# A change to a kernel

A Trainium2 kernel in raw Bass. Each change is traced through the code before it is run; then its result is given, and at the end why.

## The inputs

From the reference program:

~~~python
D_MODEL = 2048
BATCH = 1
SEQ = 256
DEPTH = 1
D_MIX = D_MODEL
D_LRU = D_MIX // 2
D_RWKV = D_MIX - D_LRU
LRU_HEADS = 8
LRU_HEAD_DIM = D_LRU // LRU_HEADS
CONV_WIDTH = 4
LRU_C = 8.0
RWKV_HEAD_DIM = 64
RWKV_HEADS = D_RWKV // RWKV_HEAD_DIM
DECAY_LORA = 64
AAA_LORA = 64
GATE_LORA = 160
RWKV_COLS = 3 * D_RWKV + DECAY_LORA + AAA_LORA + GATE_LORA
IN_COLS = 2 * D_LRU + RWKV_COLS
PEER_HEADS = 8
PEER_NKEYS = 128
PEER_EXPERTS = PEER_NKEYS * PEER_NKEYS
PEER_DQ = 256
PEER_DHALF = PEER_DQ // 2
PEER_TOPK = 16
PEER_BLOCK = 128
NORM_EPS = 1e-6
GN_EPS = 64e-5
kernel_name = "hybrid_rglru_rwkv7_peer"
~~~

The reference program's inputs, by name, type and shape:

~~~text
x: float32 [1, 256, 2048]
norm1_g: float32 [1, 2048]
w_in: float32 [1, 2048, 5408]
conv_w: float32 [1, 4, 1024]
conv_b: float32 [1, 1024]
lru_wa: float32 [1, 8, 128, 128]
lru_ba: float32 [1, 1024]
lru_wi: float32 [1, 8, 128, 128]
lru_bi: float32 [1, 1024]
lru_lambda: float32 [1, 1024]
rwkv_mu: float32 [1, 3360]
rwkv_w0: float32 [1, 1024]
rwkv_w2: float32 [1, 64, 1024]
rwkv_a0: float32 [1, 1024]
rwkv_a2: float32 [1, 64, 1024]
rwkv_g2: float32 [1, 160, 1024]
rwkv_k_k: float32 [1, 1024]
rwkv_k_a: float32 [1, 1024]
rwkv_r_k: float32 [1, 16, 64]
rwkv_lnx_w: float32 [1, 1024]
rwkv_lnx_b: float32 [1, 1024]
w_out: float32 [1, 2048, 2048]
norm2_g: float32 [1, 2048]
peer_wq: float32 [1, 2048, 2048]
peer_keys: float32 [1, 8, 2, 128, 128]
peer_u: float32 [1, 16384, 2048]
peer_v: float32 [1, 16384, 2048]
normf_g: float32 [2048]
~~~

## The kernel

This version passes the check below. Parts that the changes do not touch are left out, as marked.

~~~python
from contextlib import ExitStack
import numpy as np
import concourse.bass as bass
from concourse import mybir
F32 = mybir.dt.float32
F32R = mybir.dt.float32r
U32 = mybir.dt.uint32
BF16 = mybir.dt.bfloat16
ALU = mybir.AluOpType
ACT = mybir.ActivationFunctionType
AX_X = mybir.AxisListType.X
P = 128
SEQ = 256
NT2 = SEQ // P
D = 2048
KC = D // P
PIECE = 1024
# ... lines 18 to 21 left out
CHUNK = 64
# ... lines 23 to 30 left out
COLS = {}
# ... lines 32 to 38 left out
def w_in_order():
    def group(g):
        return [(kind, 2 * g + c) for kind in "rkv" for c in range(2)]
    lru = [(kind, c) for c in range(CT) for kind in ("xb", "gate")]
# ... lines 43 to 46 left out
ORDER = w_in_order()
# ... lines 48 to 55 left out
T_U = T_Q + N_Q
# ... lines 57 to 62 left out
U_FIRST = 65
DD = 1472
DS = D - DD
N_V_COLS = (PIECE, DD - PIECE)
V_CUTS = (0, 512, 1024, DD, D)
TOK4 = 4
LAST_TOKENS = (slice(0, 64), slice(64, SEQ))
N_TOK4 = SEQ // TOK4
S_LAG = 6
BC_TOK = 8
N_BC = SEQ // BC_TOK
N_GATHER = 6
V_RAWS, V_HIS = 4, 3
V_FIRST, V_EVERY = 10, 6
N_ONEJ, N_ONEI, N_ONEG = 4, 10, 4
N_FIRST, N_CAST = 4, 4
PICKS = HEADS * TOPK
SHIFTED = [t for t, (kind, _) in enumerate(ORDER) if kind in ("lora", "r", "k", "v")]
MU = {t: {"r": 0, "k": CT, "v": 2 * CT, "lora": 3 * CT}[ORDER[t][0]] + ORDER[t][1] for t in SHIFTED}
MARKS = [range(9, 18), range(18, 27), range(27, 36), range(36, N_IN)]
RWKV_JOBS = ["zw", "za", "gate", "ss", "kb", "bsum", "vt", "bt", "kt",
             "m1_0", "m1_1", "m0_0", "m0_1", "m3_0", "m3_1", ]
for _lv in range(1, 6):
# ... lines 86 to 109 stand in the diff
    names += [("x2", i, i) for i in range(8)]
    for t in range(N_Q):
        names.append(("tile", T_Q + t, (T_Q + t) % 2))
        names.append(("sub", t, 2 + t % 4))
    for t in range(N_U):
        names.append(("tile", T_U + t, t % NR))
    for i in range(3):
        names.append(("idx", i, NR + i))
    names += [("peer", i, i) for i in range(8)]
    uses, plan = [0] * 8, {}
    for name, i, bank in names:
        plan[name, i] = (bank, uses[bank])
        uses[bank] += 1
    return plan
PLAN = psum_plan()
def full_counts():
    counts, out = [0] * 8, {}
    for (name, i), (bank, _) in PLAN.items():
# ... lines 128 to 132 left out
def hybrid_layer_kernel(nc, a, out):
    ctx = ExitStack()
    with ctx:
        sems = {}
        def sem(name):
            if name not in sems:
                sems[name] = ctx.enter_context(nc.semaphore(name))
            return sems[name]
# ... lines 141 to 143 left out
        def place(name, shape, dt=F32):
            size = 4 * int(np.prod(shape[1:]))
            t = at(name, shape, dt, base[0])
            base[0] += (size + 31) // 32 * 32
            return t
        raw_at = base[0]
        raw = [place(f"raw{i}", [P, PIECE]) for i in range(NR)]
        lo = [at(f"lo{i}", [P, PIECE], F32R, raw_at + 4 * PIECE * i) for i in range(NR)]
        hi = [place(f"hi{i}", [P, PIECE], F32R) for i in range(NR)]
        hT_at = base[0]
        hT = place("hT", [P, 2, KC, SEQ], F32R)
        hT_hi, hT_lo = hT[:, 0], hT[:, 1]
        cols_at = base[0]
        cols = place("cols", [P, NCOL])
        ident = place("ident", [P, P])
        iota = place("iota", [P, P])
        scal = place("scal", [P, 64])
# ... lines 161 to 163 left out
        diag = [at(f"diag{i}", [P, P], F32, idx_at + o) for i, o in enumerate((448, 2080))]
        mshift_at = base[0]
        mshift = [place(f"mshift{i}", [P, 1 + SEQ]) for i in range(2)]
# ... lines 167 to 171 left out
        def ar(name, first, shape, dt=F32):
            assert first + int(np.prod(shape[1:])) * (2 if dt == BF16 else 4) // 4 <= ARENA_F, name
            return at(name, shape, dt, ARENA + 4 * first)
        Zq = ar("Zq", 0, [P, N_QUAD, SEQ, 4])
        f = [0]
        def nx(name, shape, dt=F32):
            t = ar(name, f[0], shape, dt)
            f[0] += int(np.prod(shape[1:]))
            return t
        blk_t = nx("blk", [P, P])
        blk = blk_t[:, :]
        masks = nx("masks", [P, N_MASK - 1, CHUNK])
        mU, m0, m0T = masks[:, 0:2], masks[:, 2], masks[:, 3]
        idc = nx("idc", [P, CHUNK])
        idcb = nx("idcb", [P, CHUNK], BF16)
        d0scan = nx("d0scan", [P, 8 * 65])
        wa2 = nx("wa2", [P, D_LRU])
        g2 = nx("g2", [P, 2, D_LRU])
        wai = nx("wai", [P, 2, CT, P])
        xc = nx("xc", [P, CT, SEQ])
        gate = nx("gate", [P, CT, SEQ])
        yR_hi = nx("yR_hi", [P, CT, SEQ], F32R)
        yR_lo = nx("yR_lo", [P, CT, SEQ], F32R)
        rkv = [nx(f"rkv{i}", [P, 3, 2, SEQ]) for i in range(2)]
        lora = nx("lora", [P, 3, SEQ])
        group_at = f[0]
        w65 = nx("w65", [P, 8, 65])
        aT = nx("aT", [P, 2, SEQ])
        inv_at = f[0]
        iP = nx("iP", [P, 2, SEQ])
        kk = nx("kk", [P, 2, SEQ])
        k2 = nx("k2", [P, 2, SEQ])
        bb = nx("bb", [P, 2, SEQ])
        sq = nx("sq", [P, 2, SEQ])
        gT = nx("gT", [P, 2, SEQ])
        P65 = nx("P65", [P, 8, 65])
        ARt = nx("ARt", [P, 2, 2, SEQ])
        ym_at = f[0]
        bt = nx("bt", [P, 2, SEQ])
        kt = nx("kt", [P, 2, SEQ])
        rk = nx("rk", [P, 2, SEQ])
        bon = nx("bon", [P, 2, SEQ])
        Vt = nx("Vt", [P, 2, NT2, P])
        Bt = nx("Bt", [P, 2, NT2, P])
# ... lines 216 to 222 stand in the diff
        Tm, TT = TmTT[:, 0], TmTT[:, 1]
# ... lines 224 to 230 stand in the diff
        x_sb = ar("x_sb", group_at, [P, NT2, D])
        x_sq = ar("x_sq", group_at + 4096, [P, NT2, D])
        yL_hi = ar("yL_hi", group_at, [P, CT, SEQ], F32R)
        yL_lo = ar("yL_lo", group_at + 2048, [P, CT, SEQ], F32R)
        lr = ar("lr", group_at + 4096, [P, CT, SEQ])
        li = ar("li", group_at + 6144, [P, CT, SEQ])
        la = ar("la", group_at + 8192, [P, CT, SEQ])
        lt = ar("lt", group_at + 10240, [P, CT, SEQ])
        x2 = ar("x2", 0, [P, NT2, D])
        x2_sq = ar("x2_sq", 4096, [P, 8, 512])
        keysT = ar("keysT", 20480, [P, 2 * HEADS, NKEY])
        TK = TOPK_TILE * SEQ
        qT = [ar(f"qT{i}", TK + i * SEQ, [P, SEQ]) for i in range(2)]
        tk_s = ar("tk_s", TK + 512, [P, P])
        tk_cand = ar("tk_cand", TK + 640, [P, TOPK, TOPK])
        tk_cand2 = ar("tk_cand2", TK + 896, [P, TOPK * TOPK])
# ... lines 247 to 266 left out
        oneG = [at(f"oneG{i}", [P, TOK4, P], F32, raw_at + o)
                for i, o in enumerate((51200, 53248, 69632, 71680))]
# ... lines 269 to 286 left out
        sums = ar("sums", 0, [P, NT2, DS])
# ... lines 288 to 291 left out
        ps = ctx.enter_context(nc.psum_tensor("ps", [P, 8, 512], F32))
# ... lines 293 to 322 left out
        def col(name, i=0, n=1):
            first = COLS[name][0] + i
# ... lines 325 to 334 left out
        def bank(name, i):
            return ps[:, PLAN[name, i][0]]
        def freed(name, i):
            return free[PLAN[name, i][0]]
        def wait_full(eng, name, i):
            b, n = PLAN[name, i]
            if name == "tile":
                eng.wait_ge(mm_done, 2 * i + 2)
            else:
                eng.wait_ge(full[b], FULLS[name, i])
# ... lines 345 to 348 left out
        def wait_read(eng, name, i):
            b, n = PLAN[name, i]
            eng.wait_ge(free[b], n + 1)
# ... lines 352 to 358 left out
        def dest(t):
            kind, c = ORDER[t]
# ... lines 361 to 364 left out
        def _(sync):
            xv = a["x"].rearrange("o (t p) d -> p (o t) d", p=P)
            for t in range(NT2):
                for q in range(2):
                    part = slice(PIECE * q, PIECE * q + PIECE)
                    sync.dma_start(x_sb[:, t, part], xv[:, t, part]).then_inc(sem(f"x_in{t}_{q}"), 16)
                if t == 0:
                    sync.dma_start(ident[:, :], a["consts"][:, 0:P]).then_inc(sem("ident_in"), 16)
# ... lines 373 to 434 left out
            for q in range(6):
# ... lines 436 to 440 left out
                first, end = V_CUTS[j], D if j == 3 else V_CUTS[j + 1] + (512 if j == 0 else 0)
                src = sums[:, t] if j == 3 else xg[:, :] if t and j == 0 else xr[:, t, first:end]
                sync.dma_start(outv[:, t, first:end], src).then_inc(sem("out_sent"), 16)
            sync.wait_ge(sem("out_sent"), 96)
        @block.gpsimd
        def _(pool):
# ... lines 447 to 453 left out
            pool.dma_start(blk, a["consts"][:, 2 * P:3 * P]).then_inc(sem("blk_in"), 16)
            for q in range(2):
                rows = slice(CHUNK * q, CHUNK * q + CHUNK)
                pool.dma_start(masks[rows, :, :], a["consts"][rows, 3 * P:m_end].rearrange(
                    "p (m q) -> p m q", q=P)[:, :, rows]).then_inc(sem(f"masks_in{q}"), 16)
# ... lines 459 to 525 left out
            for k in range(NT2 * PICKS):
                gather(k)
                if k >= 128 and k % 8 == 0 and k < 192:
                    q = (k - 128) // 8
                    pool.wait_ge(sem("alo_done"), 6 + q // 2)
                    t, part = q // 4, slice(q % 4 * (DD // 4), (q % 4 + 1) * (DD // 4))
                    pool.dma_start(xr[:, t, part], x2_dram[:, t * D:(t + 1) * D][:, part]).then_inc(
# ... lines 533 to 540 left out
        def _(act):
# ... lines 542 to 544 left out
            def hi_piece(n, it=0, step=2 * NR):
# ... lines 546 to 548 left out
                nc.scalar.activation(hi[n % NR][:, :], raw[n % NR][:, :], ACT.Copy).then_inc(hi_done, 1)
# ... lines 550 to 553 left out
            def squares(x, sq_out, cuts, wait_sum):
                for q, (t, j) in enumerate(SUM_ORDER):
                    wait_sum(q, t, j)
                    first, end = cuts[j], cuts[j + 1]
# ... lines 558 to 581 left out
            def result(t):
                kind, c = ORDER[t]
                wait_full(act, "tile", t)
                pb = bank("tile", t)[:, 0:SEQ]
                if kind == "xb":
                    if c:
                        act.wait_ge(sem("conv_done"), c)
                    nc.scalar.activation(xpad[:, 3:3 + SEQ], pb, ACT.Copy).then_inc(freed("tile", t), 1)
# ... lines 590 to 618 left out
            for g in range(GROUPS):
                marks = list(MARKS[g])
# ... lines 621 to 632 left out
                for c in range(2):
                    ins = nc.scalar.activation(
                        w65[:, 4 * c:4 * c + 4, 1:65],
                        bank("zw", g)[:, c * SEQ:(c + 1) * SEQ].rearrange("p (k t) -> p k t", t=CHUNK),
                        ACT.Tanh, scale=0.5, bias=hw0[:, 2 * g + c:2 * g + c + 1])
                ins.then_inc(freed("zw", g), 1)
# ... lines 639 to 642 left out
                ins.then_inc(freed("za", g), 1)
# ... lines 644 to 650 left out
                nc.scalar.activation(gT[:, :, :].rearrange("p c t -> p (c t)"), bank("gate", g),
                                     ACT.Copy).then_inc(freed("gate", g), 1)
                if 1 in ROOM[g]:
                    his(marks[0])
                act.wait_ge(sem("scan_done"), g + 1)
                nc.scalar.activation(iP[:, :, :].rearrange("p c (k t) -> p (c k) t", t=CHUNK),
                                     P65[:, :, 1:65], ACT.Exp, scale=0.5 * EXPM).then_inc(
                    sem("ip_done"), 1)
                act.wait_ge(sem("ip_done"), g + 1)
                nc.scalar.activation(P65[:, :, :], P65[:, :, :], ACT.Exp, scale=-0.5 * EXPM).then_inc(
                    sem("p_done"), 1)
                if 1 in ROOM[g]:
                    result(marks.pop(0) - 1)
                nc.scalar.activation(scal[:, 63:64], eps_c, ACT.Sqrt)
                wait_full(act, "ss", g)
                nc.scalar.activation(kn[:, :], bank("ss", g)[:, 0:8], ACT.Sqrt).then_inc(
                    freed("ss", g), 1)
                m(2)
                m(3)
                for name, dst in (("vt", Vt), ("bt", Bt), ("kt", Kt)):
                    wait_full(act, name, g)
                    nc.scalar.activation(dst[:, :, :, :].rearrange("p c k t -> p (c k t)"),
                                         bank(name, g), ACT.Copy).then_inc(freed(name, g), 1)
                m(4)
                for lv in range(1, 6):
                    for name, dst in (("t", Tm), ("tt", TT)):
                        for half in range(2):
                            job = f"{name}{lv}_{half}"
                            if (job, g) not in PLAN:
                                continue
                            wait_full(act, job, g)
                            nc.scalar.activation(
                                dst[:, 4 * half:4 * half + 4].rearrange("p a b -> p (a b)"),
# ... lines 684 to 693 stand in the diff
                        nc.scalar.activation(gsd[:, c // 2], gvar[:, c // 2], ACT.Sqrt, scale=1.0 / 64,
                                             bias=gneps_c).then_inc(sem("gsd_done"), 1)
                if g == GROUPS - 1:
                    result(N_IN - 1)
                act.wait_ge(sem("y_f32"), g + 1)
                nc.scalar.activation(yR_hi[:, 2 * g:2 * g + 2, :], yT[:, :, :], ACT.Copy).then_inc(
                    sem("yR_hi"), 1)
                assert not marks
            def hi_out(first, last):
                for n in range(first, last + 1):
                    hi_piece(2 * T_OUT + n)
            hi_out(2, 3)
            act.wait_ge(sem("yR_lo"), GROUPS)
            for c in range(CT):
                wait_full(act, "lru", c)
                nc.scalar.activation(lr[:, c], bank("lru", c)[:, 0:SEQ], ACT.Tanh, scale=0.5,
                                     bias=hba[:, c:c + 1])
                nc.scalar.activation(li[:, c], bank("lru", c)[:, SEQ:2 * SEQ], ACT.Tanh, scale=0.5,
                                     bias=hbi[:, c:c + 1]).then_inc(freed("lru", c), 1)
# ... lines 713 to 723 left out
            for h in range(2):
                act.wait_ge(sem("om_done"), h + 1)
                mine = lru_part(lt, h)
                nc.scalar.activation(mine, mine, ACT.Sqrt).then_inc(sem("om_root"), 1)
            hi_out(8, 11)
            for h in range(2):
                act.wait_ge(sem("yL_f32"), h + 1)
                nc.scalar.activation(lru_part(yL_hi, h), lru_part(lt, h), ACT.Copy).then_inc(
# ... lines 732 to 745 left out
            def scores_out(t):
                wait_full(act, "sub", t)
                nc.scalar.activation(sub[:, :, t, :], bank("sub", t)[:, 0:2 * P].rearrange(
                    "p (a b) -> p a b", a=2), ACT.Copy).then_inc(freed("sub", t), 1)
            for t in range(N_Q):
# ... lines 751 to 755 left out
                nc.scalar.activation(qT[t % 2][:, :], bank("tile", T_Q + t)[:, 0:SEQ], ACT.Copy).then_inc(
# ... lines 757 to 760 left out
            def scores_in(i, part=slice(0, SEQ)):
                wait_full(act, "tile", T_U + i)
                nc.scalar.activation(Zq[:, i // 4, part, i % 4], bank("tile", T_U + i)[:, part],
                                     ACT.Copy).then_inc(sem("z_in"), 1)
            for i in range(N_U):
# ... lines 766 to 782 left out
                if i == U_FIRST:
                    for q in range(3):
                        wait_full(act, "idx", q)
                        nc.scalar.activation(idxT[:, q], bank("idx", q)[:, 0:SEQ], ACT.Copy).then_inc(
                            freed("idx", q), 1)
            def v_hi(k):
# ... lines 789 to 792 left out
                nc.scalar.activation(vhi[i % V_HIS][:, cols_v], vraw[i % V_RAWS][:, cols_v],
                                     ACT.Copy).then_inc(hi_done, 1)
# ... lines 795 to 807 left out
            def gates_in(g):
                act.wait_ge(sem("gates_made"), g + 1)
                nc.scalar.activation(
                    Zq[:, :, TOK4 * g:TOK4 * g + TOK4, :].rearrange(
                        "p q t k -> p q (t k)").rearrange("p q (k t) -> p q k t", k=4),
                    gate_bank(g).rearrange("p (t q k) -> p q k t", t=TOK4, k=4), ACT.Copy).then_inc(
                    sem("gates_placed"), 1)
            def weights_turned(t):
                act.wait_ge(sem("wT_out"), t + 1)
                nc.scalar.activation(wT[:, t], sum_bank(t)[:, 0:P], ACT.Copy).then_inc(
# ... lines 818 to 840 left out
            def act_hi(q, part=slice(0, 4)):
                if q >= 2:
                    act.wait_ge(mm_done, 2 * T_V + 8 * (q - 1))
                nc.scalar.activation(
                    a_hi[q % 2][:, part, :].rearrange("p k (g t) -> p k g t", t=TOK4),
                    Zq[:, q].rearrange("p t k -> p (t k)").rearrange(
                        "p (g k t) -> p k g t", k=4, t=TOK4)[:, part], ACT.Copy).then_inc(
# ... lines 848 to 855 left out
            for k in range(2 * V_HIS, 2 * N_V):
                v_hi(k)
                done = k - 2 * V_HIS
# ... lines 859 to 878 left out
            for j in range(2):
                part = slice(512 * j, 512 * j + 512)
# ... lines 881 to 883 left out
        def _(dve):
            chain = [0]
            V = nc.vector
            def link(ins):
                chain[0] += 1
                ins.then_inc(sem("dve_chain"), 1)
                dve.wait_ge(sem("dve_chain"), chain[0])
# ... lines 891 to 893 left out
            def out_of(ins, name, i):
                ins.then_inc(freed(name, i), 1)
                wait_read(dve, name, i)
# ... lines 897 to 900 left out
            def ts(o, i, s1, s2, op0, op1=None):
                return V.tensor_scalar(o, i, s1, s2, op0, op1) if op1 is not None else \
                    V.tensor_scalar(o, i, s1, None, op0)
            def stt(o, i0, s, i1, op0, op1):
                return V.scalar_tensor_tensor(out=o, in0=i0, scalar=s, in1=i1, op0=op0, op1=op1)
            def diagonals(i):
                dve.wait_ge(sem("sd_done"), i)
                link(V.reciprocal(rs, sd))
                for t in range(NT2):
                    ts(diag[t][:, :], ident[:, :], rs[:, t:t + 1], None, ALU.mult).then_inc(
                        sem("diag_done"), 1)
            def sum_squares(i):
                dve.wait_ge(sem("squares_done"), 8 * i)
                V.tensor_reduce(ssq, ssq8.rearrange("p (t j) -> p t j", t=NT2), AX_X,
                                ALU.add).then_inc(sem("ssq_done"), 1)
            def turned_lo(job, gain):
                for j in range(8):
# ... lines 918 to 922 left out
                    ins.then_inc(freed(job, j), 1)
# ... lines 924 to 928 left out
            for t in range(NT2):
                dve.wait_ge(sem(f"x_in{t}_0"), 16)
# ... lines 931 to 934 left out
                V.tensor_tensor(ssq[:, t:t + 1], ssq8[:, 2 * t:2 * t + 1], ssq8[:, 2 * t + 1:2 * t + 2],
                                ALU.add).then_inc(sem("row_sum"), 1)
# ... lines 937 to 940 left out
                ts(diag[t][:, :], ident[:, :], rs[:, t:t + 1], None, ALU.mult).then_inc(
# ... lines 942 to 952 left out
            for q in range(2):
                rows = slice(CHUNK * q, CHUNK * q + CHUNK)
# ... lines 955 to 957 left out
            def result(t):
                kind, c = ORDER[t]
# ... lines 960 to 1000 left out
            def unit_rows(g, t):
                yd = y_tm[:, t].rearrange("p c (h i) -> p (c h) i", h=2)
# ... lines 1003 to 1010 left out
            for g in range(GROUPS):
                marks = list(MARKS[g])
# ... lines 1013 to 1043 left out
                out_of(ins, "kb", g)
                link(stt(bb[:, :, :], aT[:, :, :], 1.0, kk[:, :, :], ALU.add, ALU.mult))
                mark(V.tensor_tensor(bt[:, :, :], bb[:, :, :], iP[:, :, :], ALU.mult), "bk_done", g + 1)
                dve.wait_ge(sem("p_done"), g + 1)
                link(stt(ARt[:, 0].rearrange("p c (k t) -> p (c k) t", t=CHUNK),
                         kk[:, :, :].rearrange("p c (k t) -> p (c k) t", t=CHUNK), -2.0,
                         P65[:, :, 0:64], ALU.mult, ALU.mult))
                mark(V.tensor_tensor(ARt[:, 1].rearrange("p c (k t) -> p (c k) t", t=CHUNK),
                                     R.rearrange("p c (k t) -> p (c k) t", t=CHUNK),
                                     P65[:, :, 1:65], ALU.mult), "ar_done", g + 1)
                m(3)
                wait_full(dve, "bsum", g)
                out_of(V.tensor_tensor(bon[:, :, :].rearrange("p c t -> p (c t)"), bank("bsum", g),
                                       Vv.rearrange("p c t -> p (c t)"), ALU.mult), "bsum", g)
                def mask_b(mask, n):
                    return mask.unsqueeze(1).broadcast_to([P, n, CHUNK])
                def masked(job, dst):
                    return V.tensor_tensor(
                        dst, bank(job, g).rearrange("p (n w q) -> p n w q", n=4, w=2),
                        mU.unsqueeze(1).broadcast_to([P, 4, 2, CHUNK]), ALU.mult)
                for par in range(2):
                    mine = slice(4 * par, 4 * par + 4)
                    wait_full(dve, f"m1_{par}", g)
                    out_of(masked(f"m1_{par}", L1[:, mine]), f"m1_{par}", g)
                    wait_full(dve, f"m0_{par}", g)
                    out_of(V.tensor_tensor(
                        TT[:, mine, :], bank(f"m0_{par}", g)[:, 0:4 * CHUNK].rearrange(
                            "p (n q) -> p n q", n=4), mask_b(m0T, 4), ALU.mult), f"m0_{par}", g)
                    wait_full(dve, f"m3_{par}", g)
                    out_of(V.tensor_tensor(
                        Tm[:, mine, :], bank(f"m3_{par}", g)[:, 0:4 * CHUNK].rearrange(
                            "p (n q) -> p n q", n=4), mask_b(m0, 4), ALU.mult), f"m3_{par}", g)
                    both = TmTT[:, :, mine, :]
                    mark(V.tensor_tensor(both, both, idc[:, :].unsqueeze(1).unsqueeze(1).broadcast_to(
                        [P, 2, 4, CHUNK]), ALU.add), "first_inverse", 2 * g + par + 1)
                mid = marks.pop(0)
                for lv in range(1, 6):
                    for half in range(2):
                        job = f"y{lv}_{half}"
                        wait_full(dve, job, g)
                        out_of(V.tensor_tensor(Ym[:, 4 * half:4 * half + 4],
                                               bank(job, g)[:, 0:4 * CHUNK].rearrange(
                                                   "p (a q) -> p a q", a=4),
                                               mask_b(masks[:, 3 + lv], 4), ALU.mult), job, g)
                    if lv == 1:
                        for par in range(2):
                            wait_full(dve, f"m2_{par}", g)
                            out_of(masked(f"m2_{par}", L2[:, 4 * par:4 * par + 4]), f"m2_{par}", g)
                    elif lv < 4:
                        lo_piece(2 * mid + lv)
                    elif lv == 4:
# ... lines 1095 to 1122 stand in the diff
                    if c < 3:
                        m(6 + c)
                    if c == 2:
                        unit_rows(g, 0)
                los(marks[0])
                unit_rows(g, 1)
                dve.sem_inc(sem("y_rows_done"), 1)
                result(marks.pop(0) - 1)
                wait_full(dve, "yt", g)
                for c in range(2):
                    ins = ts(yT[:, c], bank("yt", g)[:, c * SEQ:(c + 1) * SEQ], cg("lnw", c),
                             cg("lnb", c), ALU.mult, ALU.add)
                out_of(ins, "yt", g)
                link(V.tensor_tensor(yT[:, :, :], yT[:, :, :], bon[:, :, :], ALU.add))
                mark(V.tensor_tensor(yT[:, :, :], yT[:, :, :], gT[:, :, :], ALU.mult), "y_f32", g + 1)
                dve.wait_ge(sem("yR_hi"), g + 1)
                mark(V.tensor_tensor(yR_lo[:, 2 * g:2 * g + 2, :], yT[:, :, :],
# ... lines 1140 to 1142 left out
            def lo_out(first, last):
                for n in range(first, last + 1):
                    lo_piece(2 * T_OUT + n)
            lo_out(2, 3)
            for h in range(2):
                wait_read(dve, "lru", LRU_HALF[h][-1])
                link(stt(lru_part(li, h), lru_part(li, h), 1.0, lru_part(xc, h), ALU.add, ALU.mult))
            lo_out(4, 5)
            for h in range(2):
                dve.wait_ge(sem("la_lt_done"), h + 1)
                link(V.tensor_tensor(lru_part(lr, h), lru_part(la, h), lru_part(la, h), ALU.mult))
                mark(stt(lru_part(lt, h), lru_part(lr, h), 1.0, lru_part(lt, h), ALU.add, ALU.mult),
# ... lines 1155 to 1158 left out
            for h in range(2):
                dve.wait_ge(sem("om_root"), h + 1)
                link(stt(lru_part(li, h), lru_part(li, h), 0.5, lru_part(lt, h), ALU.mult, ALU.mult))
                lo_out(8 + 2 * h, 8 + 2 * h)
                for c in LRU_HALF[h]:
                    link(V.tensor_tensor_scan(lr[:, c], la[:, c], li[:, c], 0.0, ALU.mult, ALU.add))
# ... lines 1165 to 1175 left out
            def add_rows(t, chunks):
                dve.wait_ge(mm_done, 2 * T_Q) if t else dve.wait_ge(sem("rows_out"), 1)
                for j in chunks:
                    xs = x2[:, t, j * 512:(j + 1) * 512]
                    V.tensor_tensor(xs, xs, bank("out", 4 * t + j), ALU.add).then_inc(
                        freed("out", 4 * t + j), 1)
            def norm_rows(t):
                dve.wait_ge(sem("squares_done"), 4 * t + 4)
                V.tensor_reduce(ssq[:, t:t + 1], ssq8[:, 4 * t:4 * t + 4], AX_X, ALU.add).then_inc(
# ... lines 1185 to 1187 left out
                ts(diag[t][:, :], ident[:, :], rs[:, t:t + 1], None, ALU.mult).then_inc(
# ... lines 1189 to 1194 left out
            def z_add(i, part=slice(0, SEQ), n=0):
                dve.wait_ge(sem("z_in"), i + n + 1)
                lo_part = slice(SEQ + part.start, SEQ + part.stop)
                V.tensor_tensor(Zq[:, i // 4, part, i % 4], bank("tile", T_U + i)[:, lo_part],
                                Zq[:, i // 4, part, i % 4], ALU.add).then_inc(freed("tile", T_U + i), 1)
# ... lines 1200 to 1246 left out
            steps.append(lambda: dve.sem_inc(sem("best_sub"), 1))
# ... lines 1248 to 1280 left out
            last = 2 * (T_U + U_FIRST) + 2
# ... lines 1282 to 1295 left out
            def one_hots(g):
                tok = slice(TOK4 * g, TOK4 * g + TOK4)
                for made, out_name, q, n in ((madeJ, "oneJ", 1, 3), (madeI, "oneI", 0, 2)):
                    if g >= n:
                        dve.wait_ge(sem(f"{out_name}_out{g % n}"), 16 * (g // n))
                    V.tensor_tensor(
                        made[g % n][:, :, :], idxT[:, q, tok].unsqueeze(2).broadcast_to([P, TOK4, P]),
                        iota[:, :].unsqueeze(1).broadcast_to([P, TOK4, P]), ALU.is_equal).then_inc(
# ... lines 1304 to 1323 left out
            def one_hot_jt(g):
# ... lines 1325 to 1331 left out
                ts(one_jt(g)[:, :, :], cast_tokens(g), p_number, None, ALU.is_equal).then_inc(
# ... lines 1333 to 1339 left out
            def summed(g):
                dve.wait_ge(sem("picks_chosen"), g + 1)
                V.tensor_reduce(wgt[:, TOK4 * g:TOK4 * g + TOK4],
                                pick_bank(g).rearrange("p (t i) -> p t i", t=TOK4), AX_X,
                                ALU.add).then_inc(sem("picks_summed"), 1)
# ... lines 1345 to 1348 left out
            for s in range(N_TOK4 + S_LAG):
# ... lines 1350 to 1353 left out
                if s % 2 == 0 and 4 <= s <= N_TOK4 + 2:
                    b = (s - 4) // 2
                    dve.wait_ge(sem("gelu_done"), b + 1)
                    part = slice(8 * b, 8 * b + 8)
                    V.tensor_tensor(wgt[:, part], wgt[:, part], idxT[:, 2, part], ALU.mult).then_inc(
# ... lines 1359 to 1387 left out
            for k in range(2 * V_HIS, 2 * N_V):
                v_lo(k)
                done = k - 2 * V_HIS
# ... lines 1391 to 1397 left out
            def add_dense(t, j):
                dve.wait_ge(mm_done, 2 * (T_V + N_V) - 1 + t)
                xs = xr[:, t, V_CUTS[j]:V_CUTS[j + 1]]
                V.tensor_tensor(xs, xs, ps[:, 3 * t + j, 0:V_CUTS[j + 1] - V_CUTS[j]], ALU.add).then_inc(
                    sem("xr_done"), 1)
            def row_sum(t):
                dve.wait_ge(sem("squares_done"), 8 + (5 if t == 0 else 8))
                V.tensor_reduce(ssq[:, t:t + 1], ssq8[:, 4 * t:4 * t + 4], AX_X, ALU.add).then_inc(
# ... lines 1406 to 1409 left out
            def scaled_out(t, xs, part):
                stt(xs, xs, rs[:, t:t + 1], gf[:, part], ALU.mult, ALU.mult).then_inc(
# ... lines 1412 to 1422 left out
            for j in range(2):
                part = slice(512 * j, 512 * j + 512)
                V.tensor_tensor(xg[:, part], xr[:, 1, part], gf[:, part], ALU.mult).then_inc(
# ... lines 1426 to 1433 left out
        def _(pe):
            def mm(o, lhsT, rhs, start, stop):
                return nc.tensor.matmul(o, lhsT, rhs, start=start, stop=stop, skip_group_check=True)
# ... lines 1437 to 1447 left out
            def tile_part(t, half, first, last):
                n = 2 * t + half
                if half == 0 and first == 0:
                    wait_free(pe, "tile", t)
                if first == 0:
                    pe.wait_ge(lo_done, n + 1)
                o = bank("tile", t)[:, 0:SEQ]
                for k in range(first, last):
                    kc = 8 * half + k
                    wh, wl = (w[n % NR][:, k * P:(k + 1) * P] for w in (hi, lo))
                    mm(o, wh, hT_hi[:, kc], kc == 0, False)
                    mm(o, wh, hT_lo[:, kc], False, False)
                    ins = mm(o, wl, hT_hi[:, kc], False, kc == 15)
                if last == 8:
                    ins.then_inc(mm_done, 1)
# ... lines 1463 to 1517 left out
            for g in range(GROUPS):
                marks = list(MARKS[g])
# ... lines 1520 to 1524 left out
                def job(name):
                    wait_free(pe, name, g)
                    return bank(name, g)
                def done(ins, name):
                    ins.then_inc(full[PLAN[name, g][0]], 1)
# ... lines 1530 to 1578 left out
                def half_rows(q):
                    return slice(CHUNK * q, CHUNK * q + CHUNK)
                def scores(kind, width, lhs, rhs, turned=False):
                    outs = [job(f"{kind}_{par}") for par in range(2)]
                    for c in range(2):
                        for t in range(NT2):
                            for q in range(2):
                                tok = slice(t * P + CHUNK * q, t * P + CHUNK * q + CHUNK)
                                at_n = width * CHUNK * (2 * c + t)
                                first, last = c == 0 and t == 0, c == 1 and t == 1
# ... lines 1589 to 1596 left out
                    for par in range(2):
                        done(ins[par], f"{kind}_{par}")
                scores("m1", 2, lambda hp, c, tok: bt[hp, c, tok], lambda hp, c, tok: ARt[hp, :, c, tok])
                scores("m0", 1, lambda hp, c, tok: bt[hp, c, tok], lambda hp, c, tok: ARt[hp, 0, c, tok],
                       turned=True)
                scores("m3", 1, lambda hp, c, tok: ARt[hp, 0, c, tok], lambda hp, c, tok: bt[hp, c, tok])
                mid = marks.pop(0)
                tile_part(mid, 0, 0, 8)
                def block(o, half, n, q_in, q_out, lhs, rhs, first):
                    rows = half_rows(q_in)
                    return mm(o[half_rows(q_out), CHUNK * n:CHUNK * n + CHUNK], lhs(rows, 4 * half + n),
                              rhs(rows, 4 * half + n), first and n == 0, n == 3)
                for lv in range(1, 6):
                    for half in range(2):
                        if lv == 1:
                            pe.wait_ge(sem("first_inverse"), 2 * g + half + 1)
                        o = job(f"y{lv}_{half}")
                        if lv > 1:
                            wait_read(pe, f"t{lv - 1}_{half}", g)
                        for q in range(2):
                            rows = half_rows(q)
                            mm(o[half_rows(1 - q), 0:4 * CHUNK].rearrange("p (a q) -> p a q", a=4),
                               identb[rows, rows],
                               idcb[rows, :].unsqueeze(1).broadcast_to([CHUNK, 4, CHUNK]), True, False)
                        for n in range(4):
                            for q in range(2):
                                ins = block(o, half, n, q, 1 - q, lambda rows, k: L1[rows, k, 0],
                                            lambda rows, k: Tm[rows, k], False)
                        done(ins, f"y{lv}_{half}")
                    if lv == 1:
                        scores("m2", 2, lambda hp, c, tok: kt[hp, c, tok], lambda hp, c, tok: ARt[hp, :, c, tok])
                    if lv < 5:
                        tile_part(mid, 1, 2 * lv - 2, 2 * lv - 1)
                    for half in range(2):
                        wait_read(pe, f"y{lv}_{half}", g)
                        if lv > 1:
                            wait_read(pe, f"tt{lv - 1}_{half}", g)
                        ot = job(f"t{lv}_{half}") if lv < 5 else None
                        ott = job(f"tt{lv}_{half}")
                        for n in range(4):
                            for q in range(2):
                                if lv < 5:
                                    it = block(ot, half, n, q, 1 - q, lambda rows, k: TT[rows, k],
                                               lambda rows, k: Ym[rows, k], True)
                                itt = block(ott, half, n, q, q, lambda rows, k: Ym[rows, k],
                                            lambda rows, k: TT[rows, k], True)
                        if lv < 5:
                            done(it, f"t{lv}_{half}")
                        done(itt, f"tt{lv}_{half}")
                    if lv < 5:
                        tile_part(mid, 1, 2 * lv - 1, 2 * lv)
                for name in ("vt", "bt", "kt", "m2_0", "m2_1"):
# ... lines 1649 to 1718 stand in the diff
                        tile_part(marks[0], 1, 0, 8)
                o = job("yt")
                pe.wait_ge(sem("y_rows_done"), g + 1)
                for c in range(2):
                    for t in range(NT2):
                        q = 2 * c + t
                        ins = nc.tensor.transpose(o[:, q * P:(q + 1) * P], y_tm[:, t, c], ident[:, :])
                done(ins, "yt")
            pe.wait_ge(sem("wai_in"), 32)
            pe.wait_ge(sem("conv_done"), CT)
            def lru_gates(c):
                wait_free(pe, "lru", c)
                for q in range(2):
                    ins = mm(bank("lru", c)[:, q * SEQ:(q + 1) * SEQ], wai[:, q, c], xc[:, c],
                             q == 0, q == 1)
                ins.then_inc(full[PLAN["lru", c][0]], 1)
# ... lines 1735 to 1759 left out
            for t in range(NT2):
                ah, al = (x[:, CT - 1, t * P:(t + 1) * P] for x in (yL_hi, yL_lo))
                for half in range(2):
                    n = n_last + half
                    for w, lhsT, e in ((hi[n % NR], ah, False), (lo[n % NR], ah, False),
                                       (hi[n % NR], al, True)):
                        for j in range(2):
                            ins = mm(bank("out", 4 * t + 2 * half + j), lhsT,
# ... lines 1768 to 1822 left out
            def weights_out(t):
                pe.wait_ge(sem("w_done"), 16 * t + 16)
                nc.tensor.transpose(sum_bank(t)[:, 0:P], wgt[:, t * P:(t + 1) * P],
                                    ident[:, :]).then_inc(sem("wT_out"), 1)
# ... lines 1827 to 1840 left out
            def dense(i, t, chunks):
                ah, al = (x[(i // 4) % 2][:, i % 4, t * P:(t + 1) * P] for x in (a_hi, a_lo))
                for w, lhsT, s, e in ((vhi[i % V_HIS], ah, i == 0, False),
                                      (vlo[i % V_RAWS], ah, False, False),
                                      (vhi[i % V_HIS], al, False, i == N_V - 1)):
                    for j in chunks:
                        first, end = V_CUTS[j], V_CUTS[j + 1]
# ... lines 1848 to 1859 left out
def _consts():
    t, s = np.arange(P)[:, None], np.arange(P)[None, :]
    eye = np.eye(P)
    same = (t // CHUNK) == (s // CHUNK)
    def pairs(lv):
        return ((t >> (lv + 1)) == (s >> (lv + 1))) & ((t >> lv) % 2 == 1) & ((s >> lv) % 2 == 0)
    blk = ((t // 64) == (s // 64)).astype(np.float32)
# ... lines 1867 to 1882 left out
def kernel(**inputs):
# ... lines 1884 to 1890 left out
    for t, (kind, c) in enumerate(ORDER):
        first = starts[kind] + c * P
        part = w_in[:, first:first + P]
# ... lines 1894 to 1911 left out
    for name, arr in arrays.items():
        arr = np.ascontiguousarray(arr)
        fed[f"in_{name}"] = arr
        aps[name] = nc.dram_tensor(f"in_{name}", arr.shape, _mybir.dt.from_np(arr.dtype),
                                   kind="ExternalInput").ap()
# ... lines 1917 to 1920 left out
~~~

## The check

Each version is built for the chip and then run in the instruction-level simulator with its race detector on. The run must end, and the outputs must be finite and agree with the reference within bounds. A version can fail by a data race, a semaphore race, a deadlock, NaN or inf, wrong values, a read of memory that it has not written, or a refusal by the build. The simulator fills memory that was never written with NaN and refuses most reads of bytes that still belong to an earlier tile.

## Change 1, to the kernel above

~~~diff
--- before.py
+++ after.py
@@ -86,24 +86,22 @@
     RWKV_JOBS += [f"y{_lv}_0", f"y{_lv}_1"] + (["m2_0", "m2_1"] if _lv == 1 else [])
     for _half in range(2):
         RWKV_JOBS += [f"{_kind}{_lv}_{_half}" for _kind in (("t", "tt") if _lv < 5 else ("tt",))]
-RWKV_JOBS += ["r0", "yc0", "st0", "sa0", "r1", "st1", "sa1", "r2", "yc1", "st2", "sa2", "r3", "sa3"]
-RWKV_JOBS += ["yt"]
+CHUNK_BANKS = {"r0": 5, "r1": 6, "yc0": 7, "yc1": 2, "st": 3, "sa": 4}
+RWKV_CHUNKS = [("r0", 0), ("r1", 0), ("yc0", 0), ("yc1", 0), ("st", 0), ("sa", 0), ("r0", 1), ("r1", 1),
+               ("st", 1), ("sa", 1), ("r0", 2), ("r1", 2), ("yc0", 1), ("yc1", 1), ("st", 2), ("sa", 2),
+               ("r0", 3), ("r1", 3), ("sa", 3)]
 def psum_plan():
     names = [("x1", i, i % 8) for i in range(8)]
-    ring = 0
     for t in range(9):
         names.append(("tile", t, t % 2))
     for g in range(GROUPS):
         for t in MARKS[g]:
             names.append(("tile", t, t % 2))
-        for job in RWKV_JOBS:
-            if job in ("r1", "r3"):
-                names.append((job, g, shared))
-                continue
-            if job in ("r0", "r2"):
-                shared = 2 + ring % 6
-            names.append((job, g, 2 + ring % 6))
-            ring += 1
+        for n, job in enumerate(RWKV_JOBS):
+            names.append((job, g, 2 + n % 6))
+        for kind, c in RWKV_CHUNKS:
+            names.append((f"{kind}_{c}", g, CHUNK_BANKS[kind]))
+        names.append(("yt", g, 5))
     for c in range(CT):
         names.append(("lru", c, (2, 3, 6, 7)[c % 4]))
     names += [("out", i, i) for i in range(8)]
@@ -216,7 +214,7 @@
         Kt = nx("Kt", [P, 2, NT2, P])
         L1 = nx("L1", [P, 8, 2, CHUNK])
         L2 = nx("L2", [P, 8, 2, CHUNK])
-        ST1 = nx("ST1", [P, 2, P])
+        ST1 = nx("ST1", [P, 2, 64])
         kn = nx("kn", [P, 8])
         gsum, gvar, gsd = (nx(name, [P, NT2, 4]) for name in ("gsum", "gvar", "gsd"))
         TmTT = ar("TmTT", inv_at, [P, 2, 8, CHUNK])
@@ -224,7 +222,7 @@
         Ym = ar("Ym", ym_at, [P, 8, CHUNK])
         Rm = ar("Rm", group_at, [P, 4, 64])
         SA = ar("SA", group_at + 256, [P, NT2, 4, 64])
-        ST = [ar("ST0", group_at + 768, [P, 2, P]), ST1]
+        ST = [ar("ST0", group_at + 768, [P, 2, 64]), ST1]
         y_tm = ar("y_tm", inv_at, [P, NT2, 2, P])
         yT = ar("yT", inv_at + 512, [P, 2, SEQ])
         ysq = ar("ysq", ym_at, [P, 4, 64])
@@ -684,10 +682,10 @@
                                 bank(job, g)[:, 0:4 * CHUNK], ACT.Copy).then_inc(freed(job, g), 1)
                 for c in range(4):
                     rows = slice(64 * (1 - c % 2), 64 * (1 - c % 2) + 64)
-                    wait_full(act, f"r{c}", g)
-                    nc.scalar.activation(Rm[rows, :, :].rearrange("p a b -> p (a b)"),
-                                         bank(f"r{c}", g)[rows, 0:256], ACT.Copy).then_inc(
-                        freed(f"r{c}", g), 1)
+                    for par in range(2):
+                        wait_full(act, f"r{par}_{c}", g)
+                        nc.scalar.activation(Rm[rows, par:4:2, :], bank(f"r{par}_{c}", g)[rows, 0:P].rearrange(
+                            "p (a b) -> p a b", a=2), ACT.Copy).then_inc(freed(f"r{par}_{c}", g), 1)
                     m(6 + c)
                     if c % 2:
                         act.wait_ge(sem("gvar_done"), 2 * g + c // 2 + 1)
@@ -1095,28 +1093,29 @@
                         result(mid - 1)
                 for c in range(4):
                     rows = slice(64 * (c % 2), 64 * (c % 2) + 64)
+                    wait_full(dve, f"sa_{c}", g)
+                    out_of(V.tensor_copy(SA[rows, c // 2].rearrange("p a b -> p (a b)"),
+                                         bank(f"sa_{c}", g)[rows, 0:256]), f"sa_{c}", g)
                     if c < 3:
-                        pcm = sq[:, c % 2].rearrange("p (c q) -> p c q", c=2)
-                        for ct in range(2):
-                            k = 4 * ct + c
-                            link(ts(pcm[:, ct], blk, P65[:, k, 64:65], None, ALU.mult))
-                    wait_full(dve, f"sa{c}", g)
-                    out_of(V.tensor_copy(SA[rows, c // 2].rearrange("p a b -> p (a b)"),
-                                         bank(f"sa{c}", g)[rows, 0:256]), f"sa{c}", g)
-                    if c < 3:
-                        wait_full(dve, f"st{c}", g)
+                        wait_full(dve, f"st_{c}", g)
+                        decay = P65[:, :, 64:65].rearrange("p (a k) o -> p a (k o)", a=2)[:, :, c:c + 1]
                         out_of(V.tensor_tensor(ST[(c + 1) % 2][:, :, :],
-                                               bank(f"st{c}", g)[:, 0:256].rearrange(
-                                                   "p (c q) -> p c q", c=2), pcm, ALU.mult),
-                               f"st{c}", g)
+                                               bank(f"st_{c}", g)[:, 0:P].rearrange(
+                                                   "p (c q) -> p c q", c=2),
+                                               decay.broadcast_to([P, 2, 64]), ALU.mult),
+                               f"st_{c}", g)
                     if c % 2:
                         t = c // 2
-                        wait_full(dve, f"yc{t}", g)
-                        yp = bank(f"yc{t}", g)[:, 0:256].rearrange("p (h i) -> p h i", h=4)
                         yd = y_tm[:, t].rearrange("p c (h i) -> p (c h) i", h=2)
-                        link(V.tensor_reduce(gsum[:, t], yp, AX_X, ALU.add))
-                        out_of(stt(yd, gsum[:, t].unsqueeze(2).broadcast_to([P, 4, 64]), -1.0 / 64, yp,
-                                   ALU.mult, ALU.add), f"yc{t}", g)
+                        yp = [bank(f"yc{par}_{t}", g)[:, 0:P].rearrange("p (h i) -> p h i", h=2)
+                              for par in range(2)]
+                        for par in range(2):
+                            wait_full(dve, f"yc{par}_{t}", g)
+                            ins = V.tensor_reduce(gsum[:, t, par:4:2], yp[par], AX_X, ALU.add)
+                        link(ins)
+                        for par in range(2):
+                            out_of(stt(yd[:, par:4:2], gsum[:, t, par:4:2].unsqueeze(2).broadcast_to(
+                                [P, 2, 64]), -1.0 / 64, yp[par], ALU.mult, ALU.add), f"yc{par}_{t}", g)
                         link(V.tensor_tensor(ysq[:, :, :], yd, yd, ALU.mult))
                         mark(V.tensor_reduce(gvar[:, t], ysq[:, :, :], AX_X, ALU.add),
                              "gvar_done", 2 * g + t + 1)
@@ -1649,70 +1648,84 @@
                     wait_read(pe, name, g)
                 def head(hl):
                     return 4 * (hl % 2) + 2 * (hl // 2)
-                def by_blocks(o, lhs, rhs, first, last):
+                def place(hl):
+                    return slice(CHUNK * (hl // 2), CHUNK * (hl // 2) + CHUNK)
+                def values(part, t, hl):
+                    return Vt[part, hl // 2, t, 64 * (hl % 2):64 * (hl % 2) + 64]
+                def from_values(t):
+                    outs = [job(f"{kind}{par}_{n}") for kind, n in (("r", 2 * t), ("yc", t)) for par in range(2)]
                     for hl in range(4):
                         for q in range(2):
-                            rows = half_rows(q)
-                            ins = mm(o[rows, CHUNK * hl:CHUNK * hl + CHUNK], lhs(rows, head(hl)),
-                                     rhs(rows, hl), first and hl == 0, last and hl == 3)
-                    return ins
+                            part, par = half_rows(q), hl % 2
+                            ins = mm(outs[par][half_rows(1 - q), place(hl)], L2[part, head(hl) + t, 0],
+                                     values(part, t, hl), hl < 2, False)
+                            mm(outs[2 + par][part, place(hl)], L2[part, head(hl) + t, 1],
+                               values(part, t, hl), hl < 2, False)
+                            if t == 0 and hl >= 2 and q == 1:
+                                done(ins, f"r{par}_0")
+                    return outs[2:]
+                oy = from_values(0)
                 for c in range(4):
                     rows, t = half_rows(c % 2), c // 2
                     turned = half_rows(1 - c % 2)
                     tok = slice(64 * c, 64 * c + 64)
-                    def values(part, hl):
-                        return Vt[part, hl // 2, t, 64 * (hl % 2):64 * (hl % 2) + 64]
-                    o = job(f"r{c}")
-                    if c % 2 == 0:
-                        oy = job(f"yc{t}")
+                    if c:
+                        o = [job(f"r{par}_{c}") if c != 2 else bank(f"r{par}_{c}", g) for par in range(2)]
+                        wait_read(pe, f"st_{c - 1}", g)
                         for hl in range(4):
-                            for q in range(2):
-                                part, place = half_rows(q), slice(CHUNK * hl, CHUNK * hl + CHUNK)
-                                ins = mm(o[half_rows(1 - q), place], L2[part, head(hl) + t, 0],
-                                         values(part, hl), hl == 0, False)
-                                mm(oy[part, place], L2[part, head(hl) + t, 1], values(part, hl),
-                                   hl == 0, False)
-                    if c:
-                        wait_read(pe, f"st{c - 1}", g)
+                            ct, par = hl // 2, hl % 2
+                            mine = half_rows(par)
+                            ins = mm(o[par][turned, place(hl)], ARt[mine, 0, ct, tok], ST[c % 2][mine, ct],
+                                     False, hl >= 2)
+                            mm(oy[par][rows, place(hl)], ARt[mine, 1, ct, tok], ST[c % 2][mine, ct],
+                               False, False)
+                            if ct:
+                                done(ins, f"r{par}_{c}")
+                    if c < 3:
+                        o = job(f"st_{c}")
                         for ct in range(2):
-                            ins = mm(o[turned, ct * P:(ct + 1) * P], ARt[:, 0, ct, tok],
-                                     ST[c % 2][:, ct], False, c % 2 == 1)
-                    done(ins, f"r{c}")
-                    if c:
-                        for ct in range(2):
-                            mm(oy[rows, ct * P:(ct + 1) * P], ARt[:, 1, ct, tok], ST[c % 2][:, ct],
+                            for par in range(2):
+                                mm(o[half_rows(par), CHUNK * ct:CHUNK * ct + CHUNK],
+                                   Kt[rows, ct, t, CHUNK * par:CHUNK * par + CHUNK],
+                                   Vt[rows, ct, t, CHUNK * par:CHUNK * par + CHUNK], ct == 0, False)
+                        if c:
+                            mm(o[:, 0:P], ident[:, :], ST[c % 2][:, :, :].rearrange("p c q -> p (c q)"),
                                False, False)
-                    if c < 3:
-                        o = job(f"st{c}")
-                        for ct in range(2):
-                            mm(o[:, ct * P:(ct + 1) * P], Kt[rows, ct, t], Vt[rows, ct, t], ct == 0, False)
-                        if c:
-                            mm(o[:, 0:256], ident[:, :], ST[c % 2][:, :, :].rearrange("p c q -> p (c q)"),
-                               False, False)
-                    osa = job(f"sa{c}")
+                    osa = job(f"sa_{c}")
                     if c == 0:
                         for half in range(2):
                             wait_read(pe, f"tt5_{half}", g)
-                    wait_read(pe, f"r{c}", g)
-                    for hl in range(4):
-                        ins = mm(osa[rows, 64 * hl:64 * hl + 64], TT[turned, head(hl) + t], Rm[turned, hl],
-                                 hl == 0, hl == 3)
-                    done(ins, f"sa{c}")
+                    for par in range(2):
+                        wait_read(pe, f"r{par}_{c}", g)
+                        for hl in (par, 2 + par):
+                            ins = mm(osa[rows, 64 * hl:64 * hl + 64], TT[turned, head(hl) + t],
+                                     Rm[turned, hl], hl == 0, hl == 3)
+                    done(ins, f"sa_{c}")
                     if c < 3:
                         m(6 + c, (0,))
                     else:
                         tile_part(marks[0], 0, 0, 2)
-                    wait_read(pe, f"sa{c}", g)
+                    wait_read(pe, f"sa_{c}", g)
                     if c < 3:
                         for ct in range(2):
-                            ins = mm(o[:, ct * P:(ct + 1) * P], Bt[rows, ct, t],
-                                     SA[rows, t, 2 * ct:2 * ct + 2].rearrange("p a b -> p (a b)"),
-                                     False, ct == 1)
-                        done(ins, f"st{c}")
+                            for par in range(2):
+                                ins = mm(o[half_rows(par), CHUNK * ct:CHUNK * ct + CHUNK],
+                                         Bt[rows, ct, t, CHUNK * par:CHUNK * par + CHUNK],
+                                         SA[rows, t, 2 * ct + par], False, ct == 1)
+                        done(ins, f"st_{c}")
                     if c % 2:
-                        done(by_blocks(oy, lambda part, n: L1[part, n + t, 1],
-                                       lambda part, hl: SA[part, t, hl], False, True), f"yc{t}")
-                    if c < 3:
+                        for hl in range(4):
+                            for q in range(2):
+                                part = half_rows(q)
+                                ins = mm(oy[hl % 2][part, place(hl)], L1[part, head(hl) + t, 1],
+                                         SA[part, t, hl], False, hl >= 2)
+                            if hl >= 2:
+                                done(ins, f"yc{hl % 2}_{t}")
+                    if c == 1:
+                        tile_part(marks[0], 1, 0, 4)
+                        oy = from_values(1)
+                        tile_part(marks.pop(0), 1, 4, 8)
+                    elif c < 3:
                         m(6 + c, (1,))
                     else:
                         tile_part(marks[0], 0, 2, 8)
~~~

### Trace

1. The diff, hunk by hunk.
 - Plan: the ring over chunk jobs becomes `CHUNK_BANKS` (r0 5, r1 6, yc0 7, yc1 2, st 3, sa 4), and `yt` goes to bank 5. The ring restarts at bank 2 in each group.
 - Buffers: `ST1` and `ST0` shrink from [P,2,128] to [P,2,64].
 - ScalarE: two `Rm` copies per chunk, one per head parity.
 - VectorE: the `pcm` block is gone, `decay` is a broadcast of `P65`, and `yc` is read from two banks.
 - TensorE: `from_values`, per-head 64-row matmuls, and tile parts split around `from_values(1)`.

2. Bank order. `RWKV_JOBS` holds 15 + 8 + 18 + 4 = 45 names, so n = 44 (`tt5_1`) is in bank 4, `tt5_0` in 3, `y5_1` in 2, `y5_0` in 7, `tt4_1` in 6 and `t4_1` in 5. The first chunk jobs follow these in banks 5, 6, 7, 2, 3, 4. TensorE asks for r0_0, r1_0, yc0_0, yc1_0, st_0, sa_0, r0_1, r1_1, st_1, sa_1, r0_2, r1_2, yc0_1, yc1_1, st_2, sa_2, r0_3, r1_3, sa_3, yt. That is `RWKV_CHUNKS` exactly, then `yt`. Each name gets one `done` and one `freed`, so the use counts agree. The next group's zw (bank 2) follows yc1_1 and its ss (bank 5) follows yt, again in program order.

3. Does every r job get its `done` once? For t = 0, `if t == 0 and hl >= 2 and q == 1` fires at hl 2 (r0_0) and hl 3 (r1_0), on the r matmul. That is the last write to that bank in this pass. For c = 1, 2 and 3, `if ct: done(ins, f"r{par}_{c}")` fires at hl 2 and 3. c = 2 uses `bank(...)` because `from_values(1)` already called `job`. Four each, closed.

4. Accumulation bits. In `from_values` the start flag is `hl < 2`. For bank 5, hl 0 starts rows 64–127 (q 0) and rows 0–63 (q 1), columns 0–63. hl 2 then writes columns 64–127 without start, with clear bits, so it overwrites. hl 1 and 3 do the same in bank 6. The Trainium skill's PSUM page says the clear covers the bank times the quadrants written, so the halves do not disturb each other. For st, each `par` starts its own half at ct 0 and ct 1 overwrites. The identity matmul at c > 0 then adds over 128 written columns. For sa the order is hl 0, 2, 1, 3, with start only at hl 0. Closed.

5. Could two row tiles write one bank and quadrant together? The PSUM page warns of this. In `from_values`, r0 rows 64–127 come only from tile q 0 and rows 0–63 only from q 1; yc is likewise split. In the state matmuls par 0 goes to banks 5 and 7, and par 1 to banks 6 and 2, so each bank sees one row tile. The switch from values to state is separated by a `wait_read` on `st_{c-1}`, which follows full-array tile work and, at c = 1, the whole of chunk 0. In st all 64-row matmuls use `rows`; the 128-row identity matmul shares those row groups. Closed.

6. Readers against writers. ScalarE reads rows 64–127 of bank 5 for c = 0, while the next write there is behind `job("r0_1")`, which needs that read. `sa_c` waits `r{par}_c` read before using `Rm[turned, hl]` for hl = par, par + 2. ScalarE writes `Rm[rows, par:4:2, :]`, the same heads, from columns ordered by hl//2, as `place` laid them. Rewriting those `Rm` rows at c + 2 waits on a later TensorE matmul, and the TensorE page has matmuls complete in program order. Closed.

7. State values. `st_c` gives head (ct, par) at partitions 64·par and columns 64·ct, which is `ST[:, ct]`. `ARt[mine, 0, ct, tok]` contracts the same 64 partitions, so the old zero off-diagonal blocks are no longer needed. `decay` selects index 4·a + c with element 64, the same k as the removed `k = 4 * ct + c`. c = 0 writes ST1, c = 1 ST0 and c = 2 ST1; the last overwrite waits on st_2 full, after TensorE's reads of ST1 at c = 1. Values agree.

8. Is `P65[:, :, 64:65].rearrange("p (a k) o -> p a (k o)", a=2)` legal? The merge joins k, with step 65, to o, of size 1. The o dimension adds no address, so the result is a regular step of 65. Whether the builder insists on step equality for a unit dimension is not printed; this stays a residual risk. The resulting operand, [P,2,1] broadcast to [P,2,64] with one PSUM input, is legal.

9. VectorE `yc`. Two reduces write `gsum[:, t, par:4:2]`, and only the second is linked. Can the first `stt` read a stale sum? VectorE's queue is strict FIFO by the PSUM page, and the wait on the second reduce comes after the first reduce. The `stt` for each bank carries that bank's `freed`, behind its reduce, and both are waited before `ysq`. Closed.

10. Space and overlays. The buffers after ST1 move 128 floats down. Counted from `group_at`, kn and the sums go from 11536 to 11408; both positions lie inside the later `lt` range 10240–12287. ST0 now ends at 896 instead of 1024. `inv_at` and `ym_at` precede ST1 and do not move. Closed.

11. Deadlock at `from_values(1)`. TensorE has by then issued `done` for sa_1, st_1, yc0_0 and yc1_0. VectorE's c = 1 path needs only these and reaches both yc releases before its `m(7)`. ScalarE has read r0_1 and r1_1, since sa_1 waited on them. At c = 2, `job("st_2")` waits on the read of st_1, which was already waited. No cycle.

12. Tile halves. `m(7, (1,))` becomes `tile_part(marks[0], 1, 0, 4)` and `tile_part(marks.pop(0), 1, 4, 8)`. Together they cover k 0–7, with one `lo_done` wait and one `mm_done` increment. If `m` is conditional on `ROOM[g]`, slot 7 would have to be present in every group; both definitions are left out, so this cannot be settled here.

13. Forecast. Nothing printed yields a failure. The riskiest new access is the shared r bank, written for two chunks and read one half at a time; `job(f"r{par}_{c}")` and `wait_read(pe, f"st_{c - 1}", g)` close it. Residual doubt lies in the unit-dimension merge and in the unconditional tile half. A pass is expected.

Verdict before the run: it passes the check (chance of passing: 77 in 100).

### Result

The version failed with a data race.

~~~text
PsumBankConflict: PSUM bank conflict (core 0): PE WRITE(ps) and the earlier PE WRITE(ps) both use PSUM bank 6, partitions 64-95, and nothing orders them: the earlier instruction is PE instruction #1195 and engine PE is only synchronized with PE instructions through #1170. PSUM collision: two Tensor Engine matmuls from different row tiles (stationary operands at SBUF partitions 0 and 64, tiling mode 64x64) write the same PSUM bank quadrant (partitions 64-127 and 64-127) without ordering. The PE array runs different row tiles of one tiling mode concurrently; on trn2 this is NRT error 1004 (PSUM_COLLISION) at 4 or more fp32 columns per matmul and silently wrong sums at 1-2 columns.
Prior Instruction I-13131 :  PE Matmult out=[dt.float32@ps_set+265280:[[4096, 64], [1, 64]]] in=[dt.float32@Vt_106_set+448:[[512, 64], [1, 64]], dt.float32@L2_110_set+896:[[1024, 64], [1, 64]]] start_tensor_calc=False stop_tensor_calc=False tile_size=(64, 64) tile_position=(0, 64) 
Current Instruction I-13150 :  PE Matmult out=[dt.float32@ps_set+265216:[[4096, 64], [1, 64]]] in=[dt.float32@ST0_120_set+8192:[[128, 64], [1, 64]], dt.float32@ARt_101_set+65664:[[1024, 64], [1, 64]]] start_tensor_calc=False stop_tensor_calc=False tile_size=(64, 64) tile_position=(64, 64) 
~~~

## Trying a fix

The earlier write, from `L2` and `Vt` partitions 0-63 into bank 6, partitions 64-127, is `from_values(1)` at hl 3, q 0. The current one, from `ST0` partitions 64-127, is chunk 2's state matmul at hl 1. Step 5 trusted `wait_read(pe, f"st_{c - 1}", g)`. For c = 2 that read answers `done(ins, f"st_{c}")` of chunk 1, issued before `from_values(1)`; likely this is PE #1170, short of #1195. The earlier write comes from the new call `oy = from_values(1)`; the tile part behind it is never waited for. The `yc1_1` bank has the same clash on partitions 0-63. TensorE must wait for an increment after `from_values(1)`. The tile's own `mm_done` supplies one, covers both banks and needs no new semaphore. At c = 1 and 3, `st_0` and `st_2` follow the value matmuls.

~~~diff
--- before.py
+++ after.py
@@ -1725,5 +1725,6 @@
                         tile_part(marks[0], 1, 0, 4)
                         oy = from_values(1)
-                        tile_part(marks.pop(0), 1, 4, 8)
+                        tile_part(marks[0], 1, 4, 8)
+                        wait_full(pe, "tile", marks.pop(0))
                     elif c < 3:
                         m(6 + c, (1,))
~~~

The last matmul of the tile raises `mm_done` to 2t + 2, and matmuls complete in program order, so the wait covers every write of `from_values(1)` before chunk 2's state matmuls. It needs nothing still to be issued, so it adds no deadlock, and buffers and bank counts stay as they are. The remaining risk is a second fault in later chunks or groups that this stop hid, or wrong values; a pass is likely. Chance of passing: 84 in 100.

The patched version passed the check.

The run confirms that no wait of TensorE between `from_values(1)` and chunk 2's state matmuls covered the values matmuls; no chip was used. The guess that #1170 is `st_1` was wrong. Counted in matmuls, the 12 of the first tile part and the first 13 of `from_values(1)`, up to hl 3, q 0, make the 25 from #1170 to #1195. So #1170 is the last matmul of `yc1_0`, 8 after `st_1`'s last, and the `job` call for `yc0_1` in `from_values(1)` is the first wait that reaches it, since VectorE waits for both yc banks before it frees either. The tile part is also not "never waited for": its readers wait for it through `wait_full`, but TensorE did not before chunk 2's state matmuls. The patch cures the fault but orders more than needed: the 12 matmuls of the second tile part must finish too. "TensorE must wait for an increment after `from_values(1)`" is too strong: one on its last matmul suffices.

## Why change 1 failed

By the message and the PSUM page, TensorE matmuls from different row tiles of one tiling mode must not write one bank and quadrant unordered. Before the change the state matmuls took all 128 rows, so they were not 64-row tiles beside the values matmuls. On a chip such an overlap is an error, but 12 full-array matmuls stand between; whether they keep the pair apart was not run.

The trace in hindsight. Step 5 failed. It asked the right question, then closed it with: "The switch from values to state is separated by a `wait_read` on `st_{c-1}`". It never checked where st_1 gets its `done`. The argument holds for c = 1, since st_0 completes after `from_values(0)`, but not for c = 2. It also leaned on intervening full-array tile work as if it were an order that the checker accepts.

Step 3 noticed that c = 2 uses `bank(...)` because `from_values(1)` had already called `job`, yet did not draw the consequence: at c = 2 no read of the r bank lies between the values matmuls and the state matmuls, so no wait on such a read can order them. A second `job` call would only have waited again for the read of r1_1. Listing row tiles would have shown par 1 alone at risk there: its state matmuls are on tile 64, while the values written to those partitions came from tile 0.

Step 13 repeated the error of step 5. It named the shared r bank as the riskiest access and then said that `job(f"r{par}_{c}")` and `wait_read(pe, f"st_{c - 1}", g)` close it, though at c = 2 the first is not called and the second waits for too early an increment. The doubts in steps 8 and 12 are not what the message reports, and the patched version passed with both places' accesses kept.

To carry over. When matmuls from different row tiles of one tiling mode write one PSUM bank quadrant, check for each trip that the increment waited for comes from a matmul at or after the other row tile's last write, or from an instruction ordered after such a matmul. A wait on an earlier increment does not order that write. Giving each row tile its own bank avoids the question.
